# A change to a kernel

A Trainium2 kernel in raw Bass. Each change is traced through the code before it is run; then its result is given, and at the end why.

## The inputs

From the reference program:

~~~python
D_MODEL = 1024
BATCH = 1
SEQ = 256
DEPTH = 1
EPS = 1e-6
CHUNK = 64
GLA_HEADS = 4
GLA_DK = 128
GLA_DV = 256
GLA_QK = GLA_HEADS * GLA_DK
GLA_V = GLA_HEADS * GLA_DV
GLA_GATE_RANK = 16
GLA_GATE_TEMP = 16.0
RET_HEADS = 4
RET_DK = 256
RET_DV = 512
RET_QK = RET_HEADS * RET_DK
RET_V = RET_HEADS * RET_DV
ROPE_BASE = 10000.0
IN_SPLITS = (GLA_QK, GLA_QK, GLA_V, GLA_V, GLA_GATE_RANK, RET_QK, RET_QK, RET_V, RET_V, D_MODEL, D_MODEL)
D_IN = sum(IN_SPLITS)
N_GROUPS = 4
EXPERTS_PER_GROUP = 8
N_EXPERTS = N_GROUPS * EXPERTS_PER_GROUP
TOP_K_IN_GROUP = 2
EXPERT_HIDDEN = 512
EXPERT_BLOCK = 128
DEPTH_2 = 2
N_MIXERS = 2
N_HGRN_LAYERS = (DEPTH_2 + 1) // 2
N_MLA_LAYERS = DEPTH_2 // 2
RMS_EPS = 1e-6
HGRN_EXPAND = 128
HGRN_HEADS = D_MODEL // HGRN_EXPAND
HGRN_VDIM = D_MODEL // HGRN_HEADS
HGRN_CHUNK = 64
MLA_HEADS = D_MODEL // 128
MLA_NOPE = 128
MLA_ROPE = 64
MLA_QK_HEAD = MLA_NOPE + MLA_ROPE
MLA_V_HEAD = 128
MLA_Q_LORA = D_MODEL // 4
ROPE_THETA = 10000.0
def setup_inputs(seed=0):
    out = dict(first_inputs(seed))
    for name, value in second_inputs(seed + 1).items():
        if name != "x":
            out[name + "_2"] = value
    return out
def setup_inputs(seed=0):
    import zlib
    import numpy as np
    out = dict(_drawn_inputs(seed))
    spreads = {}
    factors = {'gla_norm_w': 2.866,
     'router_group_b': 2.753,
     'router_expert_b': 3.168,
     'norm_mix_2': 3.07,
     'norm_ffn_2': 2.961,
     'hgrn_out_norm_2': 4.305,
     'mla_q_a_norm_2': 8.0,
     'mla_kv_a_norm_2': 8.0,
     'mla_q_norm_2': 8.0,
     'mla_k_norm_2': 8.0,
     'ffn_conv_b_2': 5.889}
    for name, (base, spread) in spreads.items():
        noise = np.random.default_rng([zlib.crc32(name.encode()), seed]).standard_normal(out[name].shape)
        drawn = base * np.exp(spread * noise) if base else spread * noise
        out[name] = __import__('jax').numpy.asarray(drawn.astype(out[name].dtype))
    for name, factor in factors.items():
        out[name] = (out[name] * factor).astype(out[name].dtype)
    return out
~~~

## The kernel

This version passes the check below. Parts that the changes do not touch are left out, as marked.

~~~python
from contextlib import ExitStack
import numpy as np
import concourse.bass as bass
from concourse import mybir
F32 = mybir.dt.float32
F32R = mybir.dt.float32r
I32 = mybir.dt.int32
U32 = mybir.dt.uint32
U8 = mybir.dt.uint8
ALU = mybir.AluOpType
ACT = mybir.ActivationFunctionType
AX = mybir.AxisListType
P = 128
T = 256
# ... lines 15 to 24 left out
FT = 22
# ... lines 26 to 45 left out
    def inc(self, *key, by=1):
        self.n += by
        self.value[key] = self.n
        return self.sem, by
# ... lines 50 to 97 left out
    def then_inc(self, sem, value):
        return self
# ... lines 100 to 120 left out
        before, fallback, after = build(quiet, quiet, quiet, quiet, quiet)
# ... lines 122 to 127 left out
        before, fallback, after = build(*engines)
# ... lines 129 to 137 left out
def layout(nc, io, out, new, banks_ps):
    low, base, top = 1152, 16512, nc.sbuf_usable_end
    made = [0]
    def at(offset, shape, dt=F32, name="t"):
        made[0] += 1
        return nc.alloc_sbuf_tensor_at(f"{name}_{made[0]}", list(shape), dt, offset=offset)
# ... lines 144 to 155 left out
    xh_at = fixed.place
# ... lines 157 to 173 left out
    def PR(name, i, n=1):
        return prm[:, PCOL[name] + i:PCOL[name] + i + n]
# ... lines 176 to 225 left out
    def add_ffn(l):
        up, dn = io["ffn_w_up_2"][l], io["ffn_w_down_2"][l]
        for j in range(FT // 2):
            add(cols(D, up, 256 * j), halves_c)
            add(cols(D, up, FT * P + 256 * j), halves_c)
            if j:
                add(dn[256 * j - 256:256 * j, :].rearrange("(k p) c -> p k c", p=P), halves_k)
        add(dn[FT * P - 256:FT * P, :].rearrange("(k p) c -> p k c", p=P), halves_k)
# ... lines 234 to 243 left out
    add_ffn(0)
    for c0, n in ((256, 256), (512, 64), (0, 256)):
# ... lines 246 to 252 stand in the diff
    add_ffn(1)
    def slot_of(u):
# ... lines 255 to 263 left out
    gla_at = m.place
    gq, gk, gv = m.new([P, 4 * T]), m.new([P, 4 * T]), m.new([P, 2, D])
    sig_at = m.place
    gg, cum, e_at = m.new([P, 8, T]), m.new([P, 4 * T]), m.place
    gE, gQE, gKE = m.new([P, 4 * T]), m.new([P, 4 * T]), m.new([P, 4 * T])
    oS = at(e_at, [P, 8, T], F32, "oS")
    Sg = m.new([P, 4, 3, P])
    sig_a, sig_b = at(sig_at, [P, 8, T], F32, "sig_a"), at(sig_at + 8192, [P, 8, T], F32, "sig_b")
    rq_at = m.place
    rq, rk = m.new([P, 4, 2, T]), m.new([P, 4, 2, T])
    oR = at(rq_at, [P, 16, T], F32, "oR")
    rv_at = m.place
    rv = m.new([P, 2, 2 * D])
    RH, RL = at(rv_at, [P, 16, T], F32R, "RH"), at(gla_at, [P, 16, T], F32R, "RL")
    rg_at = m.place
    rg = m.new([P, 16, T])
    Sr = m.new([P, 4, 3, P])
    tmp2 = at(m.place, [P, 4, T], F32, "tmp2")
# ... lines 282 to 285 left out
    gup, gd = at(rg_at, [16, 512], F32, "gup"), at(rg_at + 2048, [16, T], F32, "gd")
    xs1 = at(rv_at, [P, 2, D], F32, "xs")
    pos, posf = at(rv_at + 12288, [P, T], I32, "pos"), at(rv_at + 13312, [P, T], F32, "posf")
# ... lines 289 to 350 left out
    junk3 = at(m.place, [P, 8, 512], F32, "junk3")
    v_, g_, S_ = m.new([P, 2, D]), m.new([P, 8, T]), m.new([P, 8, 3, P])
    gained = at(m.place, [P, 2, D], F32, "gained")
# ... lines 354 to 356 left out
    rsb3, diag3 = at(low, [P, T], F32, "rsb3"), at(low + 1024, [P, 2, P], F32, "diag3")
    trigs = at(tr_end, [P, 2, 4, 2, 32], F32, "trigs")
    tr_at = tr_end - 2048
    ang2, cos2, sin2, n1 = (at(tr_at + 256 * i, [P, 2, 32], F32, "ang") for i in range(4))
    ni2 = at(tr_at + 1024, [P, 2, 32], I32, "ni")
    posi, posf2 = at(tr_at + 1280, [P, 2], I32, "posi"), at(tr_at + 1312, [P, 2], F32, "posf")
# ... lines 363 to 369 left out
    oh_at = m.place
    OH3, OL3 = m.new([P, 8, T], F32R, "OH3"), m.new([P, 8, T], F32R, "OL3")
    xs5 = at(oh_at, [P, 2, D], F32, "xs5")
    cc, cn = at(oh_at + 8192, [P, 2, 512], F32, "cc"), at(oh_at + 12288, [P, 2, 512], F32, "cn")
    kr, krot = m.new([P, 2, 64]), m.new([P, 2, 64])
    CH, CL = m.new([P, 4, T], F32R), m.new([P, 4, T], F32R)
    qn = at(m.place, [P, 8, T], F32, "qn")
    Kt, Qt, Vt = m.new([P, 2, 8, 192]), m.new([P, 2, 8, 192]), m.new([P, 2, 8, P])
    kn = m.new([P, 8, T])
    qr, kq = m.new([64, 8, T]), m.new([64, 8, T])
    ps, pt = [m.new([P, 384]) for _ in range(3)], [m.new([P, 3, P]) for _ in range(2)]
    ra = [m.new([P, 2, 4, 32]) for _ in range(4)]
# ... lines 382 to 388 left out
    NORM = Trio(new, "norm")
    MIX, GLA, RET, ANG, LB = (Trio(new, n) for n in ("mix", "gla", "ret", "angles", "lower_bound"))
    ROUTE, MOE, FALL = Trio(new, "route"), Trio(new, "experts"), Trio(new, "fallback")
# ... lines 392 to 396 left out
    def build(pe, dve, act, sp, pool):
        bank = [Bank(b) for b in banks_ps]
        b_ = [b.ap for b in bank]
# ... lines 400 to 410 left out
        def act_split(upto):
            while at_hi[0] < min(upto, len(units)):
                u = at_hi[0]
                at_hi[0] += 1
                t, v = units[u]
                act.wait_ge(*RAW[t % 2].got(t))
                if u >= N1 + 6 or 4 <= u < N1:
                    act.wait_ge(*WU.got(u - (4 if u < N1 else 6)))
                elif u >= N1 + 4:
                    act.wait_ge(*MOE.pe.got("dn", NE - 1, 1))
                elif u >= N1:
                    act.wait_ge(*MOE.pe.got(*w_used(slot_end[W_HI[(u - N1) // 2]])))
                act.activation(hi_of(u), v, ACT.Copy).then_inc(*WH.inc(u))
        def dve_split(upto):
            while at_lo[0] < min(upto, len(units)):
                u = at_lo[0]
                at_lo[0] += 1
                t, v = units[u]
                dve.wait_ge(*RAW[t % 2].got(t))
                dve.wait_ge(*WH.got(u))
                if N1 <= u < N1 + 4:
                    dve.wait_ge(*MOE.pe.got(*w_used(slot_end[W_LO[(u - N1) // 2]])))
                dve.tensor_tensor(lo_of(u), v, hi_of(u), ALU.subtract).then_inc(*WL.inc(u))
# ... lines 434 to 506 left out
        def act_norm(i, xs, wname, w0, after, between=None):
# ... lines 508 to 514 left out
            act.activation(st[:, 32:34], st[:, 16:18], ACT.Sqrt, bias=epst[:, 0:1], scale=1.0 / D).then_inc(*S.act.inc(i, "root"))
            act.wait_ge(*S.dve.got(i, "rstd"))
            act_norm_out(i, xs, H, wname, w0, between)
        def act_norm_out(i, xs, src, wname, w0, between=None):
            S = NORM
            for c in range(4):
                act.activation(xs[:, 1, 256 * c:256 * c + 256], src[:, 1, 256 * c:256 * c + 256], ACT.Copy,
                               scale=st[:, 1:2]).then_inc(*S.act.inc(i, "x", c))
# ... lines 523 to 525 left out
            for kk in range(0, 8, 2):
                act.wait_ge(*S.pe.got(i, "t", kk))
                for j in range(2):
                    act.activation(XH[:, kk + j, :], b_[kk // 2][:, j * T:(j + 1) * T], ACT.Copy,
                                   scale=PR(wname, w0 + kk + j)).then_inc(*S.act.inc(i, "h", kk + j))
        def dve_norm(i, xs, wname, w0, after, between=None):
# ... lines 532 to 598 left out
        def act_piece(i, p, wname, w0):
            act.wait_ge(*NORM.pe.got(i, "t", 2 * p))
            for j in range(2):
                k = 2 * p + j
                act.activation(XH[:, k, :], b_[4 + p][:, j * T:(j + 1) * T], ACT.Copy,
                               scale=PR(wname, w0 + k)).then_inc(*NORM.act.inc(i, "h", k))
        def act_root(i):
            act.wait_ge(*NORM.dve.got(i, "sums"))
            act.activation(st[:, 50:52], st[:, 48:50], ACT.Sqrt, bias=epst[:, 0:1], scale=1.0 / D).then_inc(*NORM.act.inc(i, "root"))
# ... lines 608 to 682 left out
        def act_gated(X, nh, scale, cum, E, S, across, zero, pause):
            n = nh * T
            c4, e4 = (x[:, 0:n].rearrange("p (h a i) -> p h a i", a=2, i=P) for x in (cum, E))
            for lv, b in enumerate(LEVELS):
                act.wait_ge(*X.dve.got("sub", lv))
                if b > 1:
                    e1, e2 = halves(E, n, b)
                    act.activation(e1, e1, ACT.Exp, scale=-scale).then_inc(*X.act.inc("e1", lv))
                    act.activation(e2, e2, ACT.Exp, scale=scale).then_inc(*X.act.inc("e2", lv))
                else:
                    act.activation(e4[:, :, 0, :], e4[:, :, 0, :], ACT.Exp, scale=-scale).then_inc(*X.act.inc("e1", lv))
                    act.activation(e4[:, :, 1, :], c4[:, :, 1, :], ACT.Exp, scale=scale).then_inc(*X.act.inc("e2", lv))
# ... lines 695 to 700 left out
            act.activation(S[:, :, 1, :], b_[across][:, :].rearrange("p (h i) -> p h i", h=4), ACT.Copy).then_inc(*X.act.inc("across"))
# ... lines 702 to 766 left out
        def act_values(X, n, dst, of_pair):
            for i in range(0, n + 2, 2):
                if i:
                    act.wait_ge(*X.pe.got("values", i - 2))
                    act.activation(dst[:, i - 2:i, :], b_[of_pair(i - 2)][:, :].rearrange("p (j n) -> p j n", j=2),
                                   ACT.Copy).then_inc(*X.act.inc("o", i - 2))
# ... lines 773 to 788 left out
        def act_rstd(X, n, src, sq, width, row, b, after, hold=()):
# ... lines 790 to 801 left out
            act.activation(row, b_[b][0:8, 0:T], ACT.Sqrt, bias=epst[0:8, 0:1], scale=1.0 / width).then_inc(*X.act.inc("rms"))
# ... lines 803 to 844 left out
        def act_gla():
# ... lines 846 to 848 left out
            for hp in range(2):
                act.wait_ge(*X.pe.got("gate", hp))
                for j in range(2):
                    h = 2 * hp + j
                    act.activation(gE[:, h * T:(h + 1) * T], b_[4 + hp][:, j * T:(j + 1) * T], ACT.Abs,
                                   bias=PR("gk_bias", h)).then_inc(*X.act.inc("abs", h))
                yield
            act.wait_ge(*X.act.got("abs", 3))
            act.activation(gE[:, :], gE[:, :], ACT.Exp, scale=-1.0).then_inc(*X.act.inc("exp"))
# ... lines 858 to 866 left out
            for h in range(5):
# ... lines 868 to 870 left out
                if h:
                    g = h - 1
                    act.wait_ge(*X.dve.got("gated", 2 * g + 1))
                    act.activation(OH[:, 2 * g:2 * g + 2, :], gg[:, 2 * g:2 * g + 2, :], ACT.Copy).then_inc(*X.act.inc("OH", g))
# ... lines 875 to 965 left out
        def act_ret():
# ... lines 967 to 970 left out
            for h in range(4):
                yield from idle(2)
                act.wait_ge(*X.dve.got("gated", 4 * h + 3))
                act.activation(RH[:, 4 * h:4 * h + 4, :], rg[:, 4 * h:4 * h + 4, :], ACT.Copy).then_inc(*X.act.inc("RH", h))
# ... lines 975 to 1020 left out
        def dve_lower_bound():
            lbp = PR("lb", 0, 8)
            dve.wait_ge(*LD["prm"].got())
            dve.tensor_tensor(w_two, PR("norm_fin", 0, 8), PR("norm_mix_2", 0, 8), ALU.mult).then_inc(*LB.dve.inc("w_two"))
# ... lines 1025 to 1147 left out
        def act_mixer():
# ... lines 1149 to 1154 left out
            def keep(t, dst, func, name, i, scale=1.0):
                act.wait_ge(*WU.got(2 * t))
                act.activation(dst[:, 2 * i:2 * i + 2, :], b_[t % 4][:, :].rearrange("p (j n) -> p j n", j=2), func,
                               scale=scale).then_inc(*MIX.act.inc(name, i))
# ... lines 1159 to 1214 left out
        def dve_mixer():
# ... lines 1216 to 1277 left out
            for i in range(4):
# ... lines 1279 to 1281 left out
                for c in range(256 // n):
                    hs = H[:, :, 256 * i + n * c:256 * i + n * c + n]
# ... lines 1284 to 1346 left out
        def act_route():
            R = ROUTE.act
# ... lines 1349 to 1355 left out
            for q in range(2):
                for t in range(2):
                    part = slice(512 * q, 512 * q + 512)
                    act.activation(uP[:, t, part].rearrange("t (four p) -> t four p", four=4),
                                   H[:, t, part].rearrange("t (p four) -> t four p", four=4), ACT.Copy,
                                   scale=st[:, t:t + 1]).then_inc(*R.inc("uP", q, t))
# ... lines 1362 to 1375 left out
        def dve_route():
            R = ROUTE.dve
# ... lines 1378 to 1464 left out
        def act_gather(r, half):
# ... lines 1466 to 1468 left out
            for j in range(4):
                d = 4 * half + j
                act.activation(xg[r % 2][:, d, :], b_[x_bank[r, half]][:, 64 * j:64 * j + 64], ACT.Copy,
                               scale=PR("norm_ffn_x", d)).then_inc(*MOE.act.inc("x", r, d))
# ... lines 1473 to 1562 left out
        def act_experts():
            M = MOE
            def weights_of(p_):
# ... lines 1566 to 1568 left out
                act.activation(sw[:, :], b_[c_bank(p_)][:, 0:T], ACT.Copy).then_inc(*M.act.inc("sw", p_))
            def down(e):
# ... lines 1571 to 1574 left out
                for j in range(2):
                    act.activation(outp[32 * i:32 * i + 32, 256 * j:256 * j + 256], b_[3][32 * j:32 * j + 32, 0:256],
                                   ACT.Copy).then_inc(*M.act.inc("out", e, j))
# ... lines 1578 to 1598 left out
        def dve_sum(p_, n):
            hs = H[:, n // 2, n % 2 * 512:n % 2 * 512 + 512]
# ... lines 1601 to 1603 left out
            dve.tensor_tensor(hs, hs, b_[c_bank(p_, n)][:, :], ALU.add).then_inc(*MOE.dve.inc("H", p_, n))
# ... lines 1605 to 1706 left out
        def act_fallback():
# ... lines 1708 to 1711 left out
            for k in range(8):
                act.wait_ge(*F.pe.got("x", k))
                act.activation(fx[:, k, :], b_[fall_bank(k)][:, 0:T], ACT.Copy, scale=PR("norm_ffn_x", k)).then_inc(*F.act.inc("x", k))
# ... lines 1715 to 1723 left out
        def dve_fallback():
# ... lines 1725 to 1729 left out
            for e in range(NE):
# ... lines 1731 to 1735 left out
                for n in range(4):
                    hs = H[:, n // 2, n % 2 * 512:n % 2 * 512 + 512]
# ... lines 1738 to 1756 left out
        def act_last_piece(p):
            act.wait_ge(*LB.dve.got("w_two"))
            act.wait_ge(*NORM.pe.got(3, "t", 2 * p))
            for j in range(2):
                k = 2 * p + j
                act.activation(XH[:, k, :], b_[LAST_BANK[p]][:, j * T:(j + 1) * T], ACT.Copy,
                               scale=w_two[:, k:k + 1]).then_inc(*NORM.act.inc(3, "h", k))
# ... lines 1764 to 1825 left out
        def act_first_root():
# ... lines 1827 to 1829 left out
            act.activation(st[:, 36:38], st[:, 24:26], ACT.Sqrt, bias=epst[:, 0:1], scale=1.0 / D).then_inc(*S.act.inc("rootH"))
        def act_first_out():
            S = LAST
            act.wait_ge(*S.dve.got("rH"))
            for t in range(2):
                act.wait_ge(*NORM.pe.got(3, "t", 6))
                act.wait_ge(*S.dve.got("G", 1, 1))
                act.activation(H[:, t, :], gained[:, t, :], ACT.Copy, scale=st[:, 4 + t:5 + t]).then_inc(*S.act.inc("H", t))
# ... lines 1838 to 1841 left out
        def unit2(t):
            return N1 + 2 * t
# ... lines 1844 to 1945 left out
        def act_hgrn_end():
            act.wait_ge(*HS[1].pe.got("sum", 3))
            act.activation(heads_r[:, 0, :], b_[5][:, 0:16], ACT.Sqrt, bias=epst[:, 0:1], scale=1.0 / 128).then_inc(*HG.act.inc("rms"))
            act_hgrn_silu(3)
            for h in range(8):
                X = HS[h // 4]
                act.wait_ge(*X.dve.got("scaled", h % 4))
                act.activation(OH2[:, h, :], o_[:, h, :], ACT.Copy).then_inc(*X.act.inc("OH", h % 4))
# ... lines 1954 to 1998 left out
        def dve_result(n, unit, made, w0, two=False):
            for i in range(4):
# ... lines 2001 to 2004 left out
                hs = H[:, :, 256 * i:256 * i + 256]
                if two and i == 0:
                    for t in range(2):
                        dve.tensor_tensor(hs[:, t, :], hs[:, t, :], b_[3 * t][:, 0:256], ALU.add).then_inc(*made.inc("H", i))
                else:
                    dve.tensor_tensor(hs, hs, b_[i].rearrange("p (t n) -> p t n", t=2), ALU.add).then_inc(*made.inc("H", i))
# ... lines 2011 to 2076 left out
        def act_hgrn():
# ... lines 2078 to 2089 left out
            for i in range(4):
                act_wide(unit2(8 + i), AHEAD, sides)
                act.wait_ge(*WU.got(unit2(8 + i) + 1))
                for t in range(2):
                    act.activation(v_[:, t, 256 * i:256 * i + 256], b_[i][:, t * 256:t * 256 + 256], ACT.Copy,
                                   scale=st[:, t:t + 1]).then_inc(*HG.act.inc("v", i))
# ... lines 2096 to 2168 left out
        def pe_ffn(l, made):
# ... lines 2170 to 2220 left out
            for j in range(FT // 2):
# ... lines 2222 to 2229 left out
            down(FT // 2 - 1, True)
        def act_ffn(l, sides):
            F = FF[l]
            def bias_and_last_tap(name, j, dst, m0):
                act.wait_ge(*F.dve.got("us", name, j))
                for h in range(2):
                    act.activation(dst[:, h, :], us[name == "u"][:, h, :], ACT.Identity,
                                   bias=PR("conv_b", 44 * l + m0 + h), scale=PR("conv_w", 132 * l + 88 + m0 + h)).then_inc(*F.act.inc(name, j, h))
            for j in range(FT // 2):
                r = j % 2
                u = unit2(ffn_tile(l, "g", j))
                act_split(u + 8)
                step(*sides)
# ... lines 2243 to 2254 stand in the diff
                if j >= 2:
                    act.wait_ge(*WU.got(unit2(ffn_tile(l, "d", j - 2)) + 1))
                act.activation(DH[r][:, :, :], hd[r][:, :, :], ACT.Copy).then_inc(*F.act.inc("DH", j))
            act_warm(ACT.Sqrt)
            act_split(unit2(ffn_tile(l, "d", FT // 2 - 1)) + 2 + AHEAD)
        def dve_ffn(l, sides):
# ... lines 2261 to 2272 left out
            def other_taps(name, j, dst, m0):
                dve.wait_ge(*F.act.got(name, j, 1))
                for h in range(2):
                    y, x, c = dst[:, h, :], us[name == "u"][:, h, :], 132 * l + m0 + h
                    dve.scalar_tensor_tensor(y[:, 1:T], x[:, 0:T - 1], PR("conv_w", c + 44), y[:, 1:T], ALU.mult,
                                             ALU.add).then_inc(*F.dve.inc(name + "1", j, h))
                    dve.wait_ge(*F.dve.got(name + "1", j, h))
                    dve.scalar_tensor_tensor(y[:, 2:T], x[:, 0:T - 2], PR("conv_w", c), y[:, 2:T], ALU.mult,
                                             ALU.add).then_inc(*F.dve.inc(name, j, h))
            for j in range(FT // 2):
                r = j % 2
                u = unit2(ffn_tile(l, "g", j))
                dve_split(u + 7)
                step(*sides)
# ... lines 2287 to 2296 stand in the diff
                dve.tensor_tensor(hd[r][:, :, :], hd[r][:, :, :], Y[1][r][:, :, :], ALU.mult).then_inc(*F.dve.inc("m", j))
                dve.wait_ge(*F.act.got("DH", j))
                dve.tensor_tensor(DL[r][:, :, :], hd[r][:, :, :], DH[r][:, :, :], ALU.subtract).then_inc(*F.dve.inc("DL", j))
            dve_split(unit2(ffn_tile(l, "d", FT // 2 - 1)) + 2 + AHEAD)
        def dve_ffn_result(l, t, c):
            hs = H[:, t, 512 * c:512 * c + 512]
            dve.wait_ge(*(WU.got(unit2(ffn_tile(l, "d", FT // 2 - 1)) + 1) if (t, c) == (1, 1) else FF[l].pe.got("sum", t, c)))
            dve.tensor_tensor(hs, hs, b_[4 + 2 * t + c][:, :], ALU.add).then_inc(*FF[l].dve.inc("H", t, c))
# ... lines 2305 to 2315 left out
        def act_block(t, c):
            act.wait_ge(*NORM.pe.got(5, "t", t, c))
            for j in range(4):
                k = 4 * c + j
                act.activation(XH[:, k, t * P:(t + 1) * P], b_[BLOCK_BANK[t, c]][:, j * P:(j + 1) * P], ACT.Copy,
                               scale=PR("norm_mix_2", 8 + k)).then_inc(*NORM.act.inc(5, "h", t, k))
        def dve_block(t, c):
            for j in range(4):
                k = 4 * c + j
                dve.wait_ge(*NORM.act.got(5, "h", t, 4 * c + 3))
# ... lines 2326 to 2338 stand in the diff
                u, n, b = unit2(C_TILE[j]), C_WIDTH[j], bank[C_BANK[j]]
                for s, key in b.taken if t == 0 else []:
# ... lines 2341 to 2351 left out
            def turn_latent(j):
# ... lines 2353 to 2356 left out
                for k in range(2):
                    for t in range(2):
# ... lines 2359 to 2367 stand in the diff
                            pe.wait_ge(*s.got(*key))
                        pe.wait_ge(*X.dve.got("CL", j, 1))
                        for k in range(2):
                            pe.wait_ge(*WH.got(u + k))
                            pe.wait_ge(*WL.got(u + k))
                            done = three(b.ap[:, 0:n], hi_of(u + k)[:, 0, c * n:(c + 1) * n], lo_of(u + k)[:, 0, c * n:(c + 1) * n],
                                         CH[:, 2 * j + k, t * P:t * P + P], CL[:, 2 * j + k, t * P:t * P + P], True, k == 0, k == 1)
                            if k == 0 and (c, t) == (1, 1):
                                done.then_inc(*WU.inc(u))
# ... lines 2377 to 2383 stand in the diff
                for t in range(2):
                    pe.transpose(b.ap[:, t * P:t * P + P], Kt[:, t, h, 0:P], ident)
                for t in range(2):
                    done = pe.transpose(b.ap[0:64, T + t * P:T + t * P + P], Kt[:, t, h, P:192], ident)
# ... lines 2388 to 2394 stand in the diff
                for t in range(2):
                    pe.transpose(b.ap[:, t * P:t * P + P], Qt[:, t, h, 0:P], ident)
                for t in range(2):
                    done = pe.transpose(b.ap[0:64, T + t * P:T + t * P + P], Qt[:, t, h, P:192], ident)
                done.then_inc(*X.pe.inc("qT", h))
                b.taken = [(X.dve, ("qr", h))]
            def score(h):
                b = bank[1]
                for s, key in b.taken:
                    pe.wait_ge(*s.got(*key))
                pe.wait_ge(*X.act.got("kq", h))
                pe.wait_ge(*X.dve.got("qr", h))
                pe.matmul(b.ap[:, 0:P], qn[:, h, 0:P], kn[:, h, 0:P], start=True, stop=False)
                pe.matmul(b.ap[:, 0:P], qr[:, h, 0:P], kq[:, h, 0:P], start=False, stop=True)
                pe.matmul(b.ap[:, P:P + T], qn[:, h, P:T], kn[:, h, :], start=True, stop=False)
                pe.matmul(b.ap[:, P:P + T], qr[:, h, P:T], kq[:, h, :], start=False, stop=True).then_inc(*X.pe.inc("score", h))
                b.taken = [(X.dve, ("masked", h, 1))]
            def turn_p(h):
                b = bank[2]
                for s, key in b.taken:
                    pe.wait_ge(*s.got(*key))
                pe.wait_ge(*X.dve.got("p", h, 1))
                for j in range(3):
                    done = pe.transpose(b.ap[:, j * P:(j + 1) * P], ps[h % 3][:, j * P:(j + 1) * P], ident)
                done.then_inc(*X.pe.inc("pT", h))
                b.taken = [(X.act, ("pt", h))]
            def attend(h):
                b, p3 = bank[3], pt[h % 2]
                for s, key in b.taken:
                    pe.wait_ge(*s.got(*key))
                pe.wait_ge(*X.act.got("pt", h))
                pe.wait_ge(*X.act.got("v", 1, 1, 1))
                pe.matmul(b.ap[:, 0:T], Vt[:, 0, h, :], p3[:, 0:2, :].rearrange("p a i -> p (a i)"), start=True, stop=False)
                pe.matmul(b.ap[:, P:T], Vt[:, 1, h, :], p3[:, 2, :], start=False, stop=True).then_inc(*X.pe.inc("attend", h))
                b.taken = [(X.act, ("OH", h)), (X.dve, ("OL", h))]
            def out(h):
                u = unit2(O_TILE) + h
                for n in range(4):
                    c, t = divmod(n, 2)
                    b = bank[4 + n]
                    for s, key in b.taken if h == 0 else []:
                        pe.wait_ge(*s.got(*key))
                    pe.wait_ge(*WH.got(u))
                    pe.wait_ge(*WL.got(u))
                    pe.wait_ge(*X.act.got("OH", h))
                    pe.wait_ge(*X.dve.got("OL", h))
                    done = three(b.ap[:, :], hi_of(u)[:, 0, 512 * c:512 * c + 512], lo_of(u)[:, 0, 512 * c:512 * c + 512],
                                 OH3[:, h, t * P:t * P + P], OL3[:, h, t * P:t * P + P], True, h == 0, h == 7)
                    if n == 3:
                        done.then_inc(*WU.inc(u))
                    elif h == 7:
                        done.then_inc(*X.pe.inc("sum", n))
                    b.taken = [(X.dve, ("sum", n))]
# ... lines 2448 to 2455 left out
            turn_latent(1)
# ... lines 2457 to 2486 stand in the diff
                u, n = unit2(C_TILE[j]), C_WIDTH[j]
                act.wait_ge(*WU.got(u + 1))
                act.activation(c_dst[j], b_[C_BANK[j]][:, 0:2 * n].rearrange("p (t n) -> p t n", t=2), ACT.Copy).then_inc(*X.act.inc("c", j))
            def rope_latent():
                act.wait_ge(*X.dve.got("r"))
                act.wait_ge(*WU.got(unit2(C_TILE[2]) + 1))
                for t in range(2):
                    act.activation(kr[:, t, :], b_[C_BANK[2]][:, 64 * t:64 * t + 64], ACT.Copy, scale=st[:, 52 + t:53 + t]).then_inc(*X.act.inc("c", 2))
            def turn_latent(j):
                act.wait_ge(*X.pe.got("cT", j))
                for k in range(2):
                    act.activation(CH[:, 2 * j + k, :], b_[T_BANK[j]][:, k * T:(k + 1) * T], ACT.Copy,
                                   scale=PR(("q_a", "kv_a")[j], k)).then_inc(*X.act.inc("CH", j, k))
            def up_done(name, i, c, t):
# ... lines 2501 to 2508 stand in the diff
                        act.wait_ge(*X.dve.got("crstd"))
                        act.activation(Kt[:, t, h0:h0 + 2, 0:P], b4[:, :, 0:P], ACT.Copy, scale=cs2[:, 14 + t:15 + t]).then_inc(*X.act.inc("k", i, c, t))
                        act.activation(Vt[:, t, h0:h0 + 2, :], b4[:, :, P:2 * P], ACT.Copy, scale=cs2[:, 14 + t:15 + t]).then_inc(*X.act.inc("v", i, c, t))
            def k_scale(i):
# ... lines 2513 to 2520 stand in the diff
                        act.activation(Qt[:, t, h0:h0 + 2, :], b_[up_bank("q", i, c, t)][:, 0:384].rearrange("p (h d) -> p h d", h=2),
                                       ACT.Copy, scale=cs2[:, 12 + t:13 + t]).then_inc(*X.act.inc("q", i, c, t))
            def q_scale(i):
                act.wait_ge(*X.dve.got("sq", sq_heads("q", i, 1, 1) + 1))
                act.activation(rr[:, 0, :, 4 * i:4 * i + 4], ss[:, 0, :, 4 * i:4 * i + 4], ACT.Sqrt, bias=epst[:, 0:1],
# ... lines 2526 to 2537 stand in the diff
                    act.wait_ge(*X.pe.got("attend", h - 2))
                act.activation(pt[h % 2][:, :, :], b_[2][:, 0:384].rearrange("p (j i) -> p j i", j=3),
                               ACT.Copy).then_inc(*X.act.inc("pt", h))
            def score(h):
                mx = 4 * h
                for i, (a, z) in enumerate(((0, P), (P, 384))):
                    act.wait_ge(*X.dve.got("-max", h, i))
                    act.activation(ps[h % 3][:, a:z], ps[h % 3][:, a:z], ACT.Exp, bias=ms[:, mx + i:mx + i + 1],
                                   accum_out=ms[:, mx + 2 + i:mx + 3 + i]).then_inc(*X.act.inc("exp", h, i))
            def attend(h):
                act.wait_ge(*X.pe.got("attend", h))
                act.activation(OH3[:, h, :], b_[3][:, 0:T], ACT.Copy).then_inc(*X.act.inc("OH", h))
            act_block(0, 0)
            act_block(0, 1)
            act_split(unit2(C_TILE[0]) + 2)
# ... lines 2553 to 2557 left out
            act.activation(st[:, 50:52], st[:, 40:42], ACT.Sqrt, bias=epst[:, 0:1], scale=1.0 / D).then_inc(*X.act.inc("root"))
            latent(1)
            act_split(unit2(K_TILE[0]) + 2)
            latent(0)
            turn_latent(1)
            act.wait_ge(*X.dve.got("cmean", 0))
# ... lines 2564 to 2597 stand in the diff
            for p in range(4):
                act_piece_squares(6, p, X.dve)
            act_root(6)
            act_split(unit2(O_TILE) + 14)
        def dve_mla():
# ... lines 2603 to 2617 left out
            def turn_latent(j):
                dve.wait_ge(*X.act.got("CH", j, 1))
                for k in range(2):
                    dve.scalar_tensor_tensor(CL[:, 2 * j + k, :], b_[T_BANK[j]][:, k * T:(k + 1) * T], PR(("q_a", "kv_a")[j], k),
                                             CH[:, 2 * j + k, :], ALU.mult, ALU.subtract).then_inc(*X.dve.inc("CL", j, k))
            def rope(x, n, dst, nh, name, i):
# ... lines 2624 to 2626 left out
                for j in range(4):
                    dve.tensor_tensor(a[j], (x1, x2, x2, x1)[j], b(j), ALU.mult).then_inc(*X.dve.inc("part", name, i, j))
# ... lines 2629 to 2646 stand in the diff
                r4 = ss[:, 1, :, hs].rearrange("p t (h o) -> p t h o", o=1)
                dve.tensor_tensor(Kt[:, :, hs, 0:P], Kt[:, :, hs, 0:P], r4.to_broadcast([P, 2, 4, P]), ALU.mult).then_inc(*X.dve.inc("knope", i))
# ... lines 2649 to 2656 stand in the diff
                            hh = 4 * i + 2 * c + h
                            sum_sq(sq_heads("q", i, c, t) + h, Qt[:, t, hh, :], ss[:, 0, t, hh:hh + 1])
            def q_scale(i):
                hs = slice(4 * i, 4 * i + 4)
                x = Qt[:, :, hs, P:192]
                dve.wait_ge(*X.dve.got("sq", sq_heads("q", i, 1, 1) + 1))
                rope(x, 0, x, 4, "q", i)
                dve.wait_ge(*X.act.got("qroot", i))
                dve.reciprocal(ss[:, 0, :, hs], rr[:, 0, :, hs]).then_inc(*X.dve.inc("qrstd", i))
                dve.wait_ge(*X.dve.got("qrstd", i))
# ... lines 2667 to 2673 stand in the diff
                    dve.wait_ge(*X.pe.got("pT", h - 3))
                dve.wait_ge(*X.pe.got("score", h))
                dve.wait_ge(*X.dve.got("qscale", h // 4))
                for i, (a, z) in enumerate(parts):
                    dve.scalar_tensor_tensor(s[:, a:z], b_[1][:, a:z], ss[:, 0, i, h:h + 1], m[:, a:z], ALU.mult,
                                             ALU.add).then_inc(*X.dve.inc("masked", h, i))
                for i, (a, z) in enumerate(parts):
                    dve.wait_ge(*X.dve.got("masked", h, i))
                    dve.tensor_reduce(ms[:, mx + i:mx + i + 1], s[:, a:z], AX.X, ALU.max, negate=True).then_inc(*X.dve.inc("-max", h, i))
            def normalize(h):
                s, mx, parts = ps[h % 3], 4 * h, ((0, P), (P, 384))
                dve.wait_ge(*X.act.got("exp", h, 1))
                dve.reciprocal(ms[:, mx:mx + 2], ms[:, mx + 2:mx + 4]).then_inc(*X.dve.inc("1/sum", h))
                dve.wait_ge(*X.dve.got("1/sum", h))
                for i, (a, z) in enumerate(parts):
                    dve.tensor_scalar(s[:, a:z], s[:, a:z], ms[:, mx + i:mx + i + 1], None, ALU.mult).then_inc(*X.dve.inc("p", h, i))
            def attend(h):
                dve.wait_ge(*X.act.got("OH", h))
                dve.tensor_tensor(OL3[:, h, :], b_[3][:, 0:T], OH3[:, h, :], ALU.subtract).then_inc(*X.dve.inc("OL", h))
# ... lines 2693 to 2697 left out
            dve_split(unit2(C_TILE[0]) + 2)
# ... lines 2699 to 2706 left out
            dve_split(unit2(K_TILE[0]) + 2)
# ... lines 2708 to 2711 left out
            dve.reciprocal(cs2[:, 12:16], cs2[:, 8:12]).then_inc(*X.dve.inc("crstd"))
            latent(2)
# ... lines 2714 to 2745 stand in the diff
                dve.wait_ge(*(WU.got(unit2(O_TILE) + 7) if n == 3 else X.pe.got("sum", n)))
                dve.tensor_tensor(hs, hs, b_[4 + n][:, :], ALU.add).then_inc(*X.dve.inc("sum", n))
# ... lines 2748 to 2755 left out
            dve_split(unit2(O_TILE) + 14)
# ... lines 2757 to 2836 left out
def kernel(**inputs):
# ... lines 2838 to 2859 left out
    for n, a in arrays.items():
        launch[f"in_{n}_dram"] = a
        io[n] = nc.dram_tensor(f"in_{n}_dram", a.shape, mybir.dt.from_np(a.dtype), kind="ExternalInput").ap()
# ... lines 2863 to 2866 left out
~~~

## The check

Each version is built for the chip and then run in the instruction-level simulator with its race detector on. The run must end, and the outputs must be finite and agree with the reference within bounds. A version can fail by a data race, a semaphore race, a deadlock, NaN or inf, wrong values, a read of memory that it has not written, or a refusal by the build. The simulator fills memory that was never written with NaN and refuses most reads of bytes that still belong to an earlier tile.

## Change 1, to the kernel above

~~~diff
--- before.py
+++ after.py
@@ -246,7 +246,6 @@
         add(cols(D, w_m, c0, n), halves_k)
     for i in range(2):
         add(cols(256, w_ku, 1024 * i, 1024), halves_k)
-    for i in range(2):
         add(cols(256, w_qu, 768 * i, 768), halves_k)
     for i in range(4):
         add(w_mo[256 * i:256 * i + 256, :].rearrange("(k p) c -> p k c", p=P), halves_k)
@@ -2243,12 +2242,14 @@
                 if j >= 2:
                     act.wait_ge(*F.act.got("silu", j - 2))
                 bias_and_last_tap("g", j, Y[0][r], 2 * j)
-                act_split(u + 9)
+                if j < FT // 2 - 1:
+                    act_split(u + 9)
                 act.wait_ge(*F.dve.got("g", j, 1))
                 if j >= 2:
                     act.wait_ge(*F.dve.got("DL", j - 2))
                 act.activation(hd[r][:, :, :], Y[0][r][:, :, :], ACT.Silu).then_inc(*F.act.inc("silu", j))
-                act_split(u + 10)
+                if j < FT // 2 - 1:
+                    act_split(u + 10)
                 step(*sides)
                 bias_and_last_tap("u", j, Y[1][r], FT + 2 * j)
                 act.wait_ge(*F.dve.got("m", j))
@@ -2287,10 +2288,12 @@
                 scaled("g", j)
                 dve_split(u + 8)
                 other_taps("g", j, Y[0][r], 2 * j)
-                dve_split(u + 9)
+                if j < FT // 2 - 1:
+                    dve_split(u + 9)
                 step(*sides)
                 scaled("u", j)
-                dve_split(u + 10)
+                if j < FT // 2 - 1:
+                    dve_split(u + 10)
                 other_taps("u", j, Y[1][r], FT + 2 * j)
                 dve.wait_ge(*F.act.got("silu", j))
                 dve.wait_ge(*F.dve.got("u", j, 1))
@@ -2326,13 +2329,15 @@
                 dve.scalar_tensor_tensor(XL[:, k, t * P:(t + 1) * P], b_[BLOCK_BANK[t, c]][:, j * P:(j + 1) * P], PR("norm_mix_2", 8 + k),
                                          XH[:, k, t * P:(t + 1) * P], ALU.mult, ALU.subtract).then_inc(*NORM.dve.inc(5, "l", t, k))
         MT = 53
-        C_TILE, K_TILE, Q_TILE, O_TILE = {1: MT, 2: MT + 1, 0: MT + 2}, (MT + 3, MT + 4), (MT + 5, MT + 6), MT + 7
+        C_TILE, K_TILE, Q_TILE, O_TILE = {1: MT, 2: MT + 1, 0: MT + 2}, (MT + 3, MT + 5), (MT + 4, MT + 6), MT + 7
         C_WIDTH, C_BANK = (256, 256, 64), {1: 0, 2: 1, 0: 2}
         c_dst = (cc[:, :, 0:256], cc[:, :, 256:512], kr[:, :, :])
         T_BANK = {1: 3, 0: 7}
-        UP_BANK = {("k", 0): 0, ("k", 1): 1, ("q", 0): 1, ("q", 1): 1}
         def up_bank(name, i, c, t):
-            return (UP_BANK[name, i] + 2 * c + t) % 4
+            return (0 if (name, i) == ("k", 0) else 4) + 2 * c + t
+        TK_BANK, TQ_BANK = (4, 5, 6, 7, 0, 1, 2, 2), (0, 3, 0, 3, 0, 0, 0, 0)
+        O_HI = (0, 0, 1, 1, 3, 4, 5, 6, 7, 7, 9, 10, 11, 12, 13)
+        O_LO = (0, 0, 0, 1, 1, 3, 4, 5, 6, 7, 7, 9, 11, 11, 12)
         def pe_mla():
             X = ML
             def latent(j, t):
@@ -2359,9 +2364,9 @@
                         done = pe.transpose(b.ap[:, k * T + t * P:k * T + t * P + P], cc[:, t, 256 * j + k * P:256 * j + (k + 1) * P], ident)
                 done.then_inc(*X.pe.inc("cT", j))
                 b.taken = [(X.dve, ("CL", j, 1))]
-            def up(name, i, j, n):
+            def up(name, i, j, n, cs=range(2)):
                 u = unit2((K_TILE if name == "k" else Q_TILE)[i])
-                for c in range(2):
+                for c in cs:
                     for t in range(2):
                         b = bank[up_bank(name, i, c, t)]
                         for s, key in b.taken:
@@ -2377,7 +2382,7 @@
                         done.then_inc(*(WU.inc(u + 1) if (c, t) == (1, 1) else X.pe.inc("up", name, i, c, t)))
                         b.taken = [(X.act, ("v" if name == "k" else "q", i, c, t))]
             def turn_k(h):
-                b = bank[4 + h % 4]
+                b = bank[TK_BANK[h]]
                 for s, key in b.taken:
                     pe.wait_ge(*s.got(*key))
                 pe.wait_ge(*X.dve.got("k", h // 4))
@@ -2388,7 +2393,7 @@
                 done.then_inc(*X.pe.inc("kT", h))
                 b.taken = [(X.act, ("kq", h))]
             def turn_q(h):
-                b = bank[0]
+                b = bank[TQ_BANK[h]]
                 for s, key in b.taken:
                     pe.wait_ge(*s.got(*key))
                 pe.wait_ge(*X.dve.got("rope", "q", h // 4, 1))
@@ -2457,30 +2462,63 @@
             latent(2, 1)
             turn_latent(0)
             up("k", 0, 1, 512)
-            up("k", 1, 1, 512)
             up("q", 0, 0, 384)
             for h in range(4):
                 turn_k(h)
-            up("q", 1, 0, 384)
-            for h in range(4, 8):
-                turn_k(h)
-            for h in range(13):
-                if h < 8:
-                    turn_q(h)
-                if 3 <= h < 11:
-                    turn_p(h - 3)
-                if 1 <= h < 9:
-                    score(h - 1)
-                if 4 <= h < 12:
-                    attend(h - 4)
-                if h >= 5:
-                    out(h - 5)
+            turn_q(0)
+            up("k", 1, 1, 512, [0])
+            turn_q(1)
+            score(0)
+            up("k", 1, 1, 512, [1])
+            turn_q(2)
+            score(1)
+            up("q", 1, 0, 384, [0])
+            turn_q(3)
+            turn_p(0)
+            score(2)
+            up("q", 1, 0, 384, [1])
+            turn_p(1)
+            score(3)
+            attend(0)
+            turn_p(2)
+            attend(1)
+            out(0)
+            turn_k(4)
+            turn_k(5)
+            turn_p(3)
+            attend(2)
+            turn_q(4)
+            turn_k(6)
+            turn_q(5)
+            attend(3)
+            score(4)
+            out(1)
+            turn_k(7)
+            turn_q(6)
+            score(5)
+            out(2)
+            turn_q(7)
+            turn_p(4)
+            score(6)
+            out(3)
+            turn_p(5)
+            score(7)
+            attend(4)
+            turn_p(6)
+            attend(5)
+            out(4)
+            turn_p(7)
+            attend(6)
+            out(5)
+            attend(7)
+            out(6)
+            out(7)
             pe_piece(6, 0, X.dve)
             pe_piece(6, 1, X.dve)
         def sq_latent(j, t):
             return {1: 0, 2: 2, 0: 4}[j] + t
         def sq_heads(name, i, c, t):
-            return 6 + 16 * (name == "q") + 8 * i + 4 * c + 2 * t
+            return 6 + 16 * i + 8 * (name == "q") + 4 * c + 2 * t
         def act_mla():
             X = ML
             def latent(j):
@@ -2501,8 +2539,8 @@
                 if (c, t) == (1, 1):
                     return WU.got(unit2((K_TILE if name == "k" else Q_TILE)[i]) + 1)
                 return X.pe.got("up", name, i, c, t)
-            def k_up(i):
-                for c in range(2):
+            def k_up(i, cs=range(2)):
+                for c in cs:
                     for t in range(2):
                         b4, h0 = b_[up_bank("k", i, c, t)][:, :].rearrange("p (h d) -> p h d", h=2), 4 * i + 2 * c
                         act.wait_ge(*up_done("k", i, c, t))
@@ -2513,8 +2551,8 @@
                 act.wait_ge(*X.dve.got("ksum", i))
                 act.activation(rr[:, 1, :, 4 * i:4 * i + 4], ss[:, 1, :, 4 * i:4 * i + 4], ACT.Sqrt, bias=epst[:, 0:1],
                                scale=1.0 / 192).then_inc(*X.act.inc("kroot", i))
-            def q_up(i):
-                for c in range(2):
+            def q_up(i, cs=range(2)):
+                for c in cs:
                     for t in range(2):
                         act.wait_ge(*up_done("q", i, c, t))
                         h0 = 4 * i + 2 * c
@@ -2526,12 +2564,12 @@
                                scale=1.0 / 192).then_inc(*X.act.inc("qroot", i))
             def turn_k(h):
                 act.wait_ge(*X.pe.got("kT", h))
-                b = b_[4 + h % 4]
+                b = b_[TK_BANK[h]]
                 act.activation(kn[:, h, :], b[:, 0:T], ACT.Copy, scale=PR("k_nope", 0)).then_inc(*X.act.inc("kn", h))
                 act.activation(kq[:, h, :], b[0:64, T:2 * T], ACT.Copy).then_inc(*X.act.inc("kq", h))
             def turn_q(h):
                 act.wait_ge(*X.pe.got("qT", h))
-                act.activation(qn[:, h, :], b_[0][:, 0:T], ACT.Copy, scale=PR("q_nope", 0)).then_inc(*X.act.inc("qn", h))
+                act.activation(qn[:, h, :], b_[TQ_BANK[h]][:, 0:T], ACT.Copy, scale=PR("q_nope", 0)).then_inc(*X.act.inc("qn", h))
             def turn_p(h):
                 act.wait_ge(*X.pe.got("pT", h))
                 if h >= 2:
@@ -2564,34 +2602,42 @@
             act.activation(cs2[:, 8:12], cs2[:, 8:12], ACT.Sqrt).then_inc(*X.act.inc("croot"))
             rope_latent()
             turn_latent(0)
+            act_split(unit2(Q_TILE[0]) + 2)
+            k_up(0)
             act_split(unit2(K_TILE[1]) + 2)
-            k_up(0)
-            act_split(unit2(Q_TILE[0]) + 2)
             k_scale(0)
-            k_up(1)
+            q_up(0)
             act_split(unit2(Q_TILE[1]) + 2)
-            k_scale(1)
-            q_up(0)
+            q_scale(0)
             for h in range(4):
                 turn_k(h)
-            q_up(1)
-            q_scale(0)
-            for h in range(4, 8):
-                turn_k(h)
-            for h in range(13):
-                if h < 8:
-                    turn_q(h)
-                if 3 <= h < 11:
-                    turn_p(h - 3)
-                if h == 1:
+            for n in range(15):
+                if 6 <= n < 9:
+                    for h in ((4, 5), (6,), (7,))[n - 6]:
+                        turn_k(h)
+                if n < 4 or 7 <= n < 10:
+                    turn_q(n if n < 4 else n - 2)
+                if n == 0:
+                    k_up(1, [0])
+                if 3 <= n < 7 or 9 <= n < 13:
+                    turn_p(n - 3 if n < 7 else n - 5)
+                if n == 4:
+                    k_scale(1)
                     q_scale(1)
-                if 1 <= h < 9:
-                    score(h - 1)
-                if 4 <= h < 12:
-                    attend(h - 4)
-                if h >= 2:
-                    act_split(unit2(O_TILE) + h - 1)
-                if h == 9:
+                if n == 7:
+                    attend(3)
+                if 1 <= n < 5 or 7 <= n < 11:
+                    score(n - 1 if n < 5 else n - 3)
+                if 4 <= n < 7 or 10 <= n < 14:
+                    attend(n - 4 if n < 7 else n - 6)
+                if n == 6:
+                    turn_q(4)
+                if n == 1:
+                    k_up(1, [1])
+                if n in (2, 3):
+                    q_up(1, [n - 2])
+                act_split(unit2(O_TILE) + O_HI[n])
+                if n == 11:
                     act_warm(ACT.Sqrt)
             for p in range(4):
                 act_piece(6, p, "norm_ffn_2", 8)
@@ -2629,18 +2675,20 @@
                 dve.wait_ge(*X.dve.got("part", name, i, 3))
                 dve.tensor_tensor(dst[:, :, :, 0:32], a[0], a[1], ALU.subtract).then_inc(*X.dve.inc("rope", name, i, 0))
                 dve.tensor_tensor(dst[:, :, :, 32:64], a[2], a[3], ALU.add).then_inc(*X.dve.inc("rope", name, i, 1))
-            def k_up(i):
-                for c in range(2):
+            def k_up(i, cs=range(2)):
+                for c in cs:
                     for t in range(2):
                         dve.wait_ge(*X.act.got("k", i, c, t))
                         for h in range(2):
                             hh = 4 * i + 2 * c + h
                             sum_sq(sq_heads("k", i, c, t) + h, Kt[:, t, hh, 0:P], ss[:, 1, t, hh:hh + 1])
-            def k_scale(i):
+            def k_sum(i):
                 hs = slice(4 * i, 4 * i + 4)
                 sr = cs2[:, 4:6].rearrange("p (t o) -> p t o", o=1).to_broadcast([P, 2, 4])
                 dve.wait_ge(*X.dve.got("sq", sq_heads("k", i, 1, 1) + 1))
                 dve.tensor_tensor(ss[:, 1, :, hs], ss[:, 1, :, hs], sr, ALU.add).then_inc(*X.dve.inc("ksum", i))
+            def k_scale(i):
+                hs = slice(4 * i, 4 * i + 4)
                 dve.wait_ge(*X.act.got("kroot", i))
                 dve.reciprocal(ss[:, 1, :, hs], rr[:, 1, :, hs]).then_inc(*X.dve.inc("krstd", i))
                 dve.wait_ge(*X.dve.got("krstd", i))
@@ -2649,8 +2697,8 @@
                 kb = krot[:, :, :].rearrange("p t (o n) -> p t o n", o=1).to_broadcast([P, 2, 4, 64])
                 dve.wait_ge(*X.dve.got("rope", "k", 0, 1))
                 dve.tensor_tensor(Kt[:, :, hs, P:192], kb, r4.to_broadcast([P, 2, 4, 64]), ALU.mult).then_inc(*X.dve.inc("k", i))
-            def q_up(i):
-                for c in range(2):
+            def q_up(i, cs=range(2)):
+                for c in cs:
                     for t in range(2):
                         dve.wait_ge(*X.act.got("q", i, c, t))
                         for h in range(2):
@@ -2667,7 +2715,7 @@
                 dve.tensor_scalar(ss[:, 0, :, hs], ss[:, 0, :, hs], float(192.0 ** -0.5), None, ALU.mult).then_inc(*X.dve.inc("qscale", i))
             def turn_q(h):
                 dve.wait_ge(*X.act.got("qn", h))
-                dve.tensor_copy(qr[:, h, :], b_[0][0:64, T:2 * T]).then_inc(*X.dve.inc("qr", h))
+                dve.tensor_copy(qr[:, h, :], b_[TQ_BANK[h]][0:64, T:2 * T]).then_inc(*X.dve.inc("qr", h))
             def score(h):
                 s, m, mx, parts = ps[h % 3], C("maskb"), 4 * h, ((0, P), (P, 384))
                 if h >= 3:
@@ -2714,32 +2762,45 @@
             turn_latent(0)
             dve.wait_ge(*ANG2.dve.got("trig", 1, 3))
             rope(kr[:, :, :].rearrange("p t (o n) -> p t o n", o=1), 1, krot[:, :, :].rearrange("p t (o n) -> p t o n", o=1), 1, "k", 0)
+            dve_split(unit2(Q_TILE[0]) + 2)
+            k_up(0)
+            k_sum(0)
             dve_split(unit2(K_TILE[1]) + 2)
-            k_up(0)
-            dve_split(unit2(Q_TILE[0]) + 2)
             k_scale(0)
-            k_up(1)
-            dve_split(unit2(Q_TILE[1]) + 2)
-            k_scale(1)
             q_up(0)
             dve.wait_ge(*X.dve.got("rope", "k", 0, 1))
             q_scale(0)
-            for h in range(13):
-                if h < 8:
-                    turn_q(h)
-                if h == 1:
-                    q_up(1)
-                if 1 <= h < 9:
-                    score(h - 1)
-                if h == 2:
+            dve_split(unit2(Q_TILE[1]) + 2)
+            for n in range(15):
+                if n < 4 or 7 <= n < 10:
+                    turn_q(n if n < 4 else n - 2)
+                if n == 0:
+                    k_up(1, [0])
+                if n == 4:
+                    k_scale(1)
+                if n == 7:
+                    attend(3)
+                if 1 <= n < 5 or 7 <= n < 11:
+                    score(n - 1 if n < 5 else n - 3)
+                if n == 1:
+                    k_up(1, [1])
+                    k_sum(1)
+                if n == 2:
+                    q_up(1, [0])
+                if n == 4:
                     dve.wait_ge(*X.dve.got("rope", "q", 0, 1))
                     q_scale(1)
-                if h >= 3:
-                    dve_split(unit2(O_TILE) + h - 2)
-                if 1 <= h < 9:
-                    normalize(h - 1)
-                if 4 <= h < 12:
-                    attend(h - 4)
+                if n >= 5:
+                    dve_split(unit2(O_TILE) + O_LO[n])
+                if 1 <= n < 5 or 7 <= n < 11:
+                    normalize(n - 1 if n < 5 else n - 3)
+                if n == 3:
+                    q_up(1, [1])
+                    dve_split(unit2(O_TILE) + O_LO[n])
+                if 4 <= n < 7 or 10 <= n < 14:
+                    attend(n - 4 if n < 7 else n - 6)
+                if n == 6:
+                    turn_q(4)
             for n in range(4):
                 c, t = divmod(n, 2)
                 hs = H[:, t, 512 * c:512 * c + 512]
~~~

### Trace

1. Hunks in order.
- Weight list: tile order becomes k0, q0, k1, q1.
- `act_ffn`, `dve_ffn`: splits `u + 9`, `u + 10` skipped on the last trip.
- `K_TILE`/`Q_TILE` interleaved; `up_bank` gives 0-3 for k0, 4-7 otherwise; new `TK_BANK`, `TQ_BANK`, `O_HI`, `O_LO`.
- PE `up` gets `cs`; `turn_k`/`turn_q` use the tables; new PE order with `turn_q(0..3)` before `turn_k(4..7)`.
- `sq_heads` renumbered.
- ACT: `cs`, bank tables, a 15-trip loop.
- DVE: `k_sum` split off `k_scale`, bank table, a 15-trip loop.

2. Tiles and keys. The merged loop adds k0, q0, k1, q1 at MT+3 to MT+6. That matches `K_TILE = (MT+3, MT+5)` and `Q_TILE = (MT+4, MT+6)`. `sq_heads` gives k0 6-13, q0 14-21, k1 22-29, q1 30-37, which is DVE's new issue order.

3. FFN splits. The cursors `at_hi`/`at_lo` only advance, and the split after the loop runs to `d` + 2 + AHEAD. Skipped units are split later, each once.

4. Loops unrolled (tq turn_q, tk turn_k, tp turn_p, s score, a attend; O = `unit2(O_TILE)`).
- ACT: n0 tq0, k_up1[0]; n1 tq1, s0, k_up1[1]; n2 tq2, s1, q_up1[0]; n3 tq3, tp0, s2, q_up1[1]; n4 tp1, k_scale1, q_scale1, s3, a0; n5 tp2, a1; n6 tk4, tk5, tp3, a2, tq4; n7 tk6, tq5, a3, s4; n8 tk7, tq6, s5; n9 tq7, tp4, s6; n10 tp5, s7, a4; n13 a7.
- DVE: n0 tq0, k_up1[0]; n1 tq1, s0, k_up1[1], k_sum1, norm0; n2 tq2, s1, q_up1[0], norm1; n3 tq3, s2, norm2, q_up1[1], split; n4 k_scale1, s3, q_scale1, norm3, a0; n6 a2, tq4; n7 tq5, a3, s4; n13 a7.
Every head appears once per function on each engine.

5. Is there a wait cycle?
- PE `turn_p(0)` needs `p` 0 (DVE n1), which follows k_up1[1] (ACT n1), which needs `up("k",1,..,[1])`, issued earlier on PE.
- ACT q_scale1 (n4) needs `sq` 37 from DVE n3, fed by ACT n3.
- ACT s3 needs DVE s3, which sits behind DVE k_scale1. That waits on `kroot` 1, issued earlier in ACT n4.
- PE `turn_q(5)` needs `qr` 4 (DVE n6), fed by ACT a2 and tq4 in n6.
- Splits: `act_split` unit u waits `WU(u - 6)`. O+2 (n4) needs k1, O+4 (n6) needs q1, O+6 (n8) needs out0, O+10 (n12) needs out4, O+12 (n14) needs out6.
- out6 needs `OL` 6 from DVE n12, behind `WH(O+10)`, which needs only out4.
Each wait points backwards. The raw-tile load waits are left out.

6. PSUM banks through `b.taken`.
- Banks 4-7: q0, tk0-3, k1, q1, out. Each writer waits for the ACT key of the last read (`q`, `kq`, `v`, `q`).
- Bank 0: k0 `v`, tq0, tq2 (`qr` 0), tk4 (`qr` 2), tq4 (`kq` 4), tq5-7.
- Bank 3: tq1, tq3 (`qr` 1), attend0 (`qr` 3).
- Bank 1: score3, tk5 (`masked` 3), score4 (`kq` 5).
- Bank 2: tp3, tk6 (`pt` 3), tk7 (`kq` 6), tp4 (`kq` 7).
DVE's `qr` copy waits for `qn`, so ACT and DVE read a tq bank in turn. The banks are guarded.

7. SBUF overlap. `qn = at(m.place, [P, 8, T], F32, "qn")` stands directly before `Kt, Qt, Vt = m.new(...)`, so `qn` starts at `Kt`'s first byte. `qn` is 8192 bytes and `Kt` is 2·8·192·4 = 12288 bytes. In floats, `qn[h]` covers 256h to 256h+255 and `Kt[t, h]` starts at 1536t + 192h.
- qn0 0-255: Kt[0,0], start of Kt[0,1].
- qn1 256-511: Kt[0,1], Kt[0,2].
- qn2 512-767: Kt[0,2], Kt[0,3].
- qn3 768-1023: all of Kt[0,4] (768-959) and Kt[0,5][0:64] (960-1023).
- qn4 1024-1279: rest of Kt[0,5], Kt[0,6][0:128].
- qn5 1280-1535: end of Kt[0,6], all of Kt[0,7].
Before the change all eight `turn_k` transposes preceded `turn_q(0)` on PE, so `Kt` was dead at the first `qn` write. Does that still hold?

8. qn0-2 touch heads 0-3 only. ACT runs `turn_k(0..3)`, each waiting `kT`, before the loop, so those bytes have been consumed. These three writes close.

9. qn3. ACT n0 writes `Kt[:, t, 4:6, 0:P]`. DVE n0 squares it. ACT n3 then runs `act.activation(qn[:, h, :], b_[TQ_BANK[h]][:, 0:T], ...)` for h = 3, over floats 768-1023. That write comes after DVE's squares, because ACT n2 waited on `-max` 1, a later count of the same DVE semaphore. It destroys K of heads 4 and 5 for t = 0 before `turn_k(4)` and `turn_k(5)` have read them.

10. The next access. DVE n3 waits `X.act.got("qn", 3)`. DVE n4 runs `k_scale(1)`: `dve.tensor_tensor(Kt[:, :, hs, 0:P], Kt[:, :, hs, 0:P], r4...)` with `hs = 4:8`. Its input covers floats 768-895 and 960-1087. Floats 768-895 and 960-1023 were last written under the name `qn`, and the `qn` 3 wait makes this so on every schedule. The read of `Kt` meets bytes that belong to another tensor.

11. The same instruction's write. PE `score(3)` reads `qn[:, 3, ...]`, waiting `masked` 2, `kq` 3 and `qr` 3. DVE's `k_scale(1)` waits only `kroot` 1 and `krstd` 1. `kroot` 1 follows ACT's wait on `pT` 1, and `turn_p(1)` is issued before `score(3)`. DVE's wait on `score` 3 comes after `k_scale(1)`. The DVE write to 768-1023 and PE's read of qn3 are therefore unordered: a race on the output side of that instruction.

12. Later places. ACT tq4 (end of n6) writes 1024-1279, including Kt[0,6][0:128], and PE `turn_k(6)` follows `turn_q(4)` with no wait on `qn` 4. tq5 overwrites Kt[0,7] before `turn_k(7)`. The same fault recurs. `ps[h % 3]` stays guarded by `pT` h-3, and `pt[h % 2]` by `attend` h-2. `attend` waits `v` (1,1,1), issued in ACT n1. No space grows and no new operand type appears.

13. Weighing. No build refusal and no deadlock was found. The first fault is DVE's `k_scale(1)` in n4. Its read of `Kt` heads 4-5 falls on bytes owned by `qn`; that read is ordered after the `qn` write, so it is not itself a race, and it is certain on every schedule. The unordered write against `score(3)` belongs to the same instruction and ranks a close second, since the input is taken before the output. Wrong values for heads 4 and 5 would follow, and could for heads 3, 6 and 7, if neither were reported. The forecast is a refused read of memory holding another tile's data.

Verdict before the run: it reads memory that it has not written, or goes out of bounds (chance of passing: 3 in 100).

### Result

The version failed with a data race.

~~~text
RaceCondition: Single-core race (core 0)
WRITE(t_178_226) without proper synchronization with prior op READ(qn_177_225) which is PE instruction #7844, but this WRITE is only synchronized with PE instructions through #7843.
Prior Instruction I-15802 :  PE Matmult wait:S[mla_dve]>=82 out=[dt.float32@bank1_set:[[512, 128], [1, 128]]] in=[dt.float32@t_181_229_set+768:[[2048, 128], [1, 128]], dt.float32@qn_177_225_set+768:[[2048, 128], [1, 128]]] start_tensor_calc=True stop_tensor_calc=False tile_size=(128, 128) tile_position=(0, 0) 
Current Instruction I-20224 : DVE TensorTensor wait:S[mla_dve]>=92 out=[dt.float32@t_178_226_set+768:[[3072, 128], [1536, 2], [192, 4], [1, 128]]] in=[dt.float32@t_178_226_set+768:[[3072, 128], [1536, 2], [192, 4], [1, 128]], dt.float32@t_199_247_set+20:[[32, 128], [8, 2], [1, 4], [0, 128]]] op=AluOpType.mult  update:S[mla_dve]++1
~~~

## Trying a fix

Step 11 found this race: PE instruction #7844 is `score(3)` reading `qn` at 768, and the DVE write at +768 is `k_scale(1)` on `Kt`. Step 7 gives the overlap. A repair can give `qn` bytes that are free; each head's transposed-out `Qt` columns 0:P are, which also cures step 12.

~~~diff
--- before.py
+++ after.py
@@ -373,5 +373,4 @@
     kr, krot = m.new([P, 2, 64]), m.new([P, 2, 64])
     CH, CL = m.new([P, 4, T], F32R), m.new([P, 4, T], F32R)
-    qn = at(m.place, [P, 8, T], F32, "qn")
     Kt, Qt, Vt = m.new([P, 2, 8, 192]), m.new([P, 2, 8, 192]), m.new([P, 2, 8, P])
     kn = m.new([P, 8, T])
@@ -2410,7 +2409,7 @@
                 pe.wait_ge(*X.act.got("kq", h))
                 pe.wait_ge(*X.dve.got("qr", h))
-                pe.matmul(b.ap[:, 0:P], qn[:, h, 0:P], kn[:, h, 0:P], start=True, stop=False)
+                pe.matmul(b.ap[:, 0:P], Qt[:, 0, h, 0:P], kn[:, h, 0:P], start=True, stop=False)
                 pe.matmul(b.ap[:, 0:P], qr[:, h, 0:P], kq[:, h, 0:P], start=False, stop=True)
-                pe.matmul(b.ap[:, P:P + T], qn[:, h, P:T], kn[:, h, :], start=True, stop=False)
+                pe.matmul(b.ap[:, P:P + T], Qt[:, 1, h, 0:P], kn[:, h, :], start=True, stop=False)
                 pe.matmul(b.ap[:, P:P + T], qr[:, h, P:T], kq[:, h, :], start=False, stop=True).then_inc(*X.pe.inc("score", h))
                 b.taken = [(X.dve, ("masked", h, 1))]
@@ -2570,5 +2569,6 @@
             def turn_q(h):
                 act.wait_ge(*X.pe.got("qT", h))
-                act.activation(qn[:, h, :], b_[TQ_BANK[h]][:, 0:T], ACT.Copy, scale=PR("q_nope", 0)).then_inc(*X.act.inc("qn", h))
+                act.activation(Qt[:, :, h, 0:P], b_[TQ_BANK[h]][:, 0:T].rearrange("p (t n) -> p t n", t=2), ACT.Copy,
+                               scale=PR("q_nope", 0)).then_inc(*X.act.inc("qn", h))
             def turn_p(h):
                 act.wait_ge(*X.pe.got("pT", h))
~~~

`Kt` no longer shares bytes with the transposed queries. The new write to `Qt` waits for `qT` of its head, after both transposes and the squares, and the rope writes touch only columns P:192. No space or semaphore count grows. The remaining risks are a left-out use of `qn`, a detector that treats the interleaved heads as overlapping, and a second fault in the new order that the first one hid. A pass is likely. Chance of passing: 82 in 100.

The patched version passed the check.

The run confirms that the reported race is gone and that, in the patched version, no other fault the check looks for remains on the executed paths; the patched version was not run on a chip. The patch cures the fault: `Kt` shares no bytes with the transposed queries, and no wait is added. It keeps the new order and gives up only the separate tensor `qn`. That no left-out line used `qn` was a risk that the forecast named.

## Why change 1 failed

The rule comes from the message: a write must be synchronized with every earlier read of its bytes by another engine, under any name. Before the change, all eight `turn_k` preceded `turn_q(0)` on PE.

A chip would be harmed: `qn` 3 overwrites K of heads 4 and 5 that `turn_k(4)` and `turn_k(5)` have not yet read. The Trainium skill's "Trainium Architecture — The Big Picture" says engines order themselves only through semaphores.

The trace in hindsight. Steps 7 and 11 found the overlap and the exact pair; step 13 ranked it second. It forecast "a refused read of memory holding another tile's data", "since the input is taken before the output". Two things were assumed without checking: that the simulator tracks ownership by name among tensors placed with `alloc_sbuf_tensor_at`, and that such a check precedes the race check within one instruction. Nothing printed states either. The first assumption enters at step 10, which treats the bytes as belonging to another tensor once `qn` 3 has written them. The printed code allocates no pool tiles, and ACT `k_up(1, [0])` had written those bytes as `Kt` before `qn` 3 overwrote them; the race followed from printed waits. Whether the read would be refused once the write is ordered after `score(3)` remains open: the patched version removes the overlap, so its run does not test that.

Step 12 overstates "tq5 overwrites Kt[0,7] before `turn_k(7)`". That transpose waits for `kq` 6, issued before tq5, so the two are unordered. The float ranges of step 7 recount correctly.

To carry over. When a change interleaves two phases in a raw Bass kernel, list each tensor placed with `at(...)` over another and check, in element offsets, that the last access of the old tenant is ordered before the first write of the new one. Where one instruction both reads aliased bytes and writes them unordered against another engine's read, the race reported here was the write.
